# A change to a kernel

A Trainium2 kernel in raw Bass. Each change is traced through the code before it is run; then its result is given, and at the end why.

## The inputs

From the reference program:

~~~python
D_MODEL = 1024
BATCH = 1
SEQ = 256
DEPTH = 2
CHUNK = 64
HEAD_DIM = 64
ROT_DIM = HEAD_DIM // 4
ROPE_THETA = 500000.0
N_HEADS_A = 6
N_HEADS_B = 5
N_HEADS_C = 5
WIDTH_A = N_HEADS_A * HEAD_DIM
WIDTH_B = N_HEADS_B * HEAD_DIM
WIDTH_C = N_HEADS_C * HEAD_DIM
MIX_WIDTH = WIDTH_A + WIDTH_B + WIDTH_C
IDX_HEADS = 8
IDX_DIM = 64
TOPK_MAX = 256
PREV_CHUNKS = 8
BAND = (PREV_CHUNKS + 1) * CHUNK
REL_CLIP = 128
Q_BLOCK = 128
N_BRANCH = 3
FFN_HIDDEN = -(-8 * D_MODEL // (3 * 256)) * 256
RMS_EPS = 1e-6
FORGET_BIAS_LO = 2.0
FORGET_BIAS_HI = 6.0
SPLIT_SIZES = (WIDTH_A, WIDTH_A, WIDTH_A, IDX_HEADS * IDX_DIM, IDX_DIM, IDX_HEADS,
               3 * WIDTH_B, 3 * WIDTH_C, N_HEADS_C, N_BRANCH * D_MODEL)
IN_WIDTH = sum(SPLIT_SIZES)
N_MIXERS = 2
MOBA_HEADS = 16
MOBA_BLOCK = 256
MOBA_TOPK = 3
MOBA_Q_CHUNK = 32
DIL_GROUPS = ((128, 1), (512, 4), (2048, 16))
DIL_HEADS_PER_GROUP = 4
DIL_HEADS = DIL_HEADS_PER_GROUP * len(DIL_GROUPS)
DIL_BLOCK = 128
def setup_inputs(seed=0):
    out = dict(first_inputs(seed))
    for name, value in second_inputs(seed + 1).items():
        if name != "x":
            out[name + "_2"] = value
    return out
def setup_inputs(seed=0):
    import zlib
    import numpy as np
    out = dict(_drawn_inputs(seed))
    spreads = {}
    factors = {'ada_b': 3.32, 'norm1_g': 3.155}
    for name, (base, spread) in spreads.items():
        noise = np.random.default_rng([zlib.crc32(name.encode()), seed]).standard_normal(out[name].shape)
        drawn = base * np.exp(spread * noise) if base else spread * noise
        out[name] = __import__('jax').numpy.asarray(drawn.astype(out[name].dtype))
    for name, factor in factors.items():
        out[name] = (out[name] * factor).astype(out[name].dtype)
    return out
~~~

## The kernel

This version passes the check below. Parts that the changes do not touch are left out, as marked.

~~~python
from contextlib import ExitStack
import numpy as np
import concourse.bass as bass
from concourse import mybir
F32 = mybir.dt.float32
F32R = mybir.dt.float32r
I32 = mybir.dt.int32
ALU = mybir.AluOpType
ACT = mybir.ActivationFunctionType
AX_X = mybir.AxisListType.X
P = 128
S = 256
NT = S // P
D = 1024
KT = D // P
CW = 512
DEPTH = 2
DH = 64
# ... lines 19 to 75 left out
def constants():
# ... lines 77 to 93 left out
    at, cols = {}, 0
    for name, a in parts:
        at[name] = (cols, cols + a.shape[1])
# ... lines 97 to 100 left out
        self.sem, self.name, self.known, self.new = sem, name, book[0], book[1]
        self.count = 0
    def mark(self, event):
        self.count += 1
        self.new[self.name, event] = self.count
        return 1
    def at(self, event):
        return self.known[self.name, event] if self.known else 1
# ... lines 109 to 117 left out
            u["tiles"] = [[(k, (k - k0) // step)] for k in order]
# ... lines 119 to 122 left out
    def chunk(key, src, row0, ktiles, col0, ncols, steps=None):
# ... lines 124 to 128 left out
            u["tiles"] = [[(k0 + i, i)] for i in range(n)] if steps is None else steps[k0 // UNIT_K]
# ... lines 130 to 150 left out
        return dict(key=("ada", l, c), kind="ada", units=units, bank=FIRST_BANK.get((l, c), c % 2))
# ... lines 152 to 213 left out
        for cc, b in BRANCHES:
# ... lines 215 to 218 left out
        for cc in range(D // CW):
# ... lines 220 to 234 left out
        for cc in range(1 if l + 1 < DEPTH else 0, D // CW):
# ... lines 236 to 243 left out
        for cc in range(2):
# ... lines 245 to 249 left out
        for cc in range(2):
# ... lines 251 to 276 left out
def program(nc, ctx, dram, out, cat, book):
# ... lines 278 to 307 left out
    X, _ = place("x_rows", [P, NT, D])
    O, o_at = place("o_rows", [P, NT, D])
    HT, turned_at = place("turned", [P, KT, 2, S], F32R)
    SUM_LO, _ = place("sum_low", [P, 2, CW], F32R)
    ONES_R, _ = place("ones_rounded", [P, P], F32R)
    ONES = ONES_R[:, :].bitcast(F32)
    RAW, _ = place("raw_units", [P, NR, UNIT_K, CW])
    HI_, _ = place("hi_units", [P, NH, UNIT_K, CW], F32R)
    LO, _ = place("lo_units", [P, NH, UNIT_K, CW], F32R)
    VEC, _ = place("row_vectors", [P, NV, CW])
    PROJ, union = place("proj_rows", [P, NT, PROJ_W])
    GATES, gates_at = place("gate_rows", [P, NT, 3 * D])
    ADA_G, _ = place("ada_units", [P, NG, UNIT_K, CW], at=gates_at)
    ADA_P, _ = place("ada_units_3", [P, NPR, UNIT_K, CW], at=union)
    assert NPR * UNIT_K * CW <= NT * PROJ_W
    AT, _ = place("turned_wide", [P, DFF // P, 2, S], F32R, at=union)
    TG, _ = place("ffn_tanh", [P, 2, NT, CW], at=union + FFN // P * 2 * S * 4)
    RT, _ = place("mlp_relu", [P, 2, NT, CW], at=union + DFF // P * 2 * S * 4)
# ... lines 326 to 328 left out
    MOD, mod_at = place("mod_rows", [P, 6 * D], at=-(-one_end // 64) * 64)
    SUM_HI, _ = place("mod_rounded", [P, 6 * D], F32R, at=mod_at)
    ADA_U, _ = place("ada_units_4", [P, NU, UNIT_K, CW], at=mod_at + 6 * CW * 4)
    FIRST, _ = place("first_biases", [P, 4 * CW], at=turned_at + 4 * 2 * S * 4)
    free_at = [mod_at]
    def in_mod(name, shape):
        t, at = place(name, shape, at=free_at[0])
# ... lines 336 to 342 left out
    QKV, _ = place("qkv_rows", [P, NT, 3 * D], at=union)
    RTMP, _ = place("rotary_tmp", [P, 2, CW], at=union + DFF // P * 2 * S * 4)
# ... lines 345 to 348 left out
    SM, _ = place("scores", [P, 3, 3 * P])
# ... lines 350 to 352 left out
    WHOLE, _ = place("branch_turned", [P, 4, 2, S], F32R, at=o_at)
    MIXED, _ = place("mixed_turned", [P, 2, 2, S], F32R, at=mb_at)
    assert 4 * 2 * S * 4 <= NT * D * 4 and mb_at + 2 * 2 * S * 4 <= cm_at
    BT = [WHOLE[:, 0], WHOLE[:, 1], MIXED[:, 0], MIXED[:, 1], WHOLE[:, 2], WHOLE[:, 3]]
    ADA_M, _ = place("ada_units_2", [P, NC, UNIT_K, CW], at=pt_at)
    assert pt_at + NC * UNIT_K * CW * 4 <= cm_at + HC * 3 * P * 4
    n_early, n_const = cat["inv"][1], cat["dil0"][0]
    CON, _ = place("constants", [P, n_const])
    DILM, _ = place("dilated_masks", [P, 3, S], at=cm_at)
    SMALL, _ = place("small", [P, 420])
    SQ = SM[:, :, :].rearrange("p a b -> p (a b)")[:, 0:NT * CW].rearrange("p (t n) -> p t n", t=NT)
    POS, _ = place("positions_int", [P, NT], I32)
    RB, _ = place("rel_rows", [DEPTH * HB, 2 * REL + 1], at=cm_at)
    RE, _ = place("rel_extended", [DEPTH * HB, 3 * P], at=cm_at + 2048)
# ... lines 367 to 384 left out
    BANK = [ctx.enter_context(nc.psum_tensor(f"bank{i}", [P, CW], F32)) for i in range(8)]
    SB_ = (4, 5)
    TQ, TP = 6, 7
# ... lines 388 to 391 left out
    HALF = DIL_H // 2
# ... lines 393 to 406 left out
              "rows": [sem(f"ada_in_3_{i}") for i in range(NPR)], "upper": [sem(f"ada_in_4_{i}") for i in range(NU)],
# ... lines 408 to 421 left out
    drained = signal("drained")
# ... lines 423 to 425 left out
    rows = signal("rows")
    act_side = signal("act_side")
# ... lines 428 to 467 left out
    def freed_by(vec):
# ... lines 469 to 471 left out
        if what in ("norm1_g", "norm2_g"):
            return drained, ("ada", ix[0], ix[1] + (2 if what == "norm1_g" else 8))
        if what in ("ada_b", "b_in", "b_gate"):
            return drained, ({"ada_b": "ada", "b_in": "proj", "b_gate": "gate"}[what], *ix)
# ... lines 476 to 480 left out
    def _(sp):
        sp.dma_start(COND, dram["c"].rearrange("b (p k) -> (b p) k", p=P)).then_inc(c_in, 16)
        sp.dma_start(CON[:, 0:n_early], dram["constants"][:, 0:n_early]).then_inc(const_in, 16)
        for item in stream:
            if item["kind"] == "vec":
                n = item["index"]
                if n >= NV:
                    signal_, event = freed_by(vectors[n - NV])
                    sp.wait_ge(signal_.sem, signal_.at(event))
                (name, *ix), col0, ncols = item["src"]
                a = dram[name]
                row = (a[ix[0]:ix[0] + 1, :] if ix else a.rearrange("(a n) -> a n", a=1))[:, col0:col0 + ncols]
                sp.dma_start(VEC[:, n % NV, 0:ncols], row.to_broadcast([P, ncols])).then_inc(vec_in[n % NV], 16)
                continue
            old = item["evicts"]
            if old is not None and old["kind"] == "w":
                sp.wait_ge(lo_ready.sem, lo_ready.at((old["index"], old["n"] - 1)))
            elif old is not None:
                sp.wait_ge(ada_done_by(old).sem, ada_done_by(old).at(old["index"]))
# ... lines 500 to 506 stand in the diff
                    sp.dma_start(CON[:, n_early:n_const], dram["constants"][:, n_early:n_const]).then_inc(late_const_in, 16)
                if (l, c, i) == (0, 2, 2):
                    sp.dma_start(X[:, :, :], dram["x"][0].rearrange("(t p) d -> p t d", p=P)).then_inc(x_in, 16)
                src = dram["ada_w"][l].rearrange("(p k) n -> p k n", p=P)[:, i * UNIT_K:(i + 1) * UNIT_K, c * CW:(c + 1) * CW]
                sp.dma_start(ada_raw(item), src).then_inc(ada_in[item["home"]][item["slot"]], 16)
            else:
                if item["src"][0] == "tiles":
# ... lines 514 to 521 left out
                if key == dil_at:
                    sp.wait_ge(masked.sem, masked.at((DEPTH - 1, HI + HB + HC - 1)))
                    a0, b0 = cat["dil0"][0], cat["dil2"][1]
                    sp.dma_start(DILM[:, :, :], dram["constants"][:, a0:b0].rearrange("p (g k) -> p g k", g=3)).then_inc(dil_in, 16)
                sp.dma_start(RAW[:, item["slot"], 0:n, 0:ncols], a).then_inc(raw_in[item["slot"]], 16)
        for t in range(NT):
            if t == 0:
                sp.wait_ge(rows.sem, rows.at(("h", ("end2", 1), 0, 1)))
            else:
                sp.wait_ge(vec_used.sem, vec_used.at(("ln_mlp_b", 1, 1)))
            sp.dma_start(out[0, t * P:(t + 1) * P, :], X[:, t, :]).then_inc(out_in, 16)
        sp.wait_ge(out_in, 16 * NT)
    @block.gpsimd
    def _(pool):
        def gain_rows(half):
            pool.wait_ge(x_in, 16)
            g = vec_ready(pool, ("norm1_g", 0, half))
            cols = slice(half * CW, (half + 1) * CW)
# ... lines 540 to 544 left out
        def modulation_sum(u):
            pool.wait_ge(ada_in["mod"][0], 16 * (u["turn"] + 1))
            total = MOD[:, u["c"] * CW:(u["c"] + 1) * CW]
            for k in range(UNIT_K):
# ... lines 549 to 551 left out
                if kt:
                    ins.then_inc(pool_chain.sem, pool_chain.mark(("scaled", u["c"], kt)))
                    pool.wait_ge(pool_chain.sem, pool_chain.at(("scaled", u["c"], kt)))
# ... lines 555 to 561 left out
        def first_weights():
            n, n2 = HALF * NT, 2 * NT
# ... lines 564 to 569 left out
            pool.wait_ge(act_side.sem, act_side.at(("group_exp", 0)))
# ... lines 571 to 603 left out
    def _(pe):
        todo = [c for c in chunks]
        def pair_free(c):
            what, i, *half = c["before"]
            if half == [1] and what in ("wo", "mo") or c["before"] == ("ffo", 1, 1):
                pe.wait_ge(vec_used.sem, vec_used.at(("final_g", 1) if what == "ffo" else ({"wo": "ln_mix_b", "mo": "ln_mlp_b"}[what], i, 1)))
                return
            if what == "mit":
                pe.wait_ge(rows.sem, rows.at(("sum", i, half[0] + 1)))
# ... lines 613 to 618 stand in the diff
            else:
                pe.wait_ge(drained.sem, drained.at(c["before"]))
        def unit(c, i, A, tiles=range(NT), only=None, amid=None):
            u = c["units"][i]
            if i == 0 and tiles[0] == 0 and not only and c["before"] is not None:
                pair_free(c)
            s, w = u["index"] % NH, u["ncols"]
            nt = [(a, b) for tile in u["tiles"] for a, b in tile]
            pe.wait_ge(hi_ready.sem, hi_ready.at(u["index"]))
            for m, (a, b) in enumerate(nt):
                if only is not None and m != only:
# ... lines 630 to 643 left out
            elif i == len(c["units"]) - 1:
                ins.then_inc(product.sem, product.mark(("first tile", c["key"])))
        def tile_free(c, i):
            what, l, n = c["before"]
# ... lines 648 to 656 left out
            elif what == "fft":
                pe.wait_ge(drained.sem, drained.at(c["before"]))
# ... lines 659 to 677 left out
        def turned_product(key, between=None):
# ... lines 679 to 684 left out
        def ending(A, following=None):
# ... lines 686 to 726 left out
                    .then_inc(product.sem, product.mark(c["key"]))
                return
            pe.matmul(BANK[SB_[c["bank"]]][:, :], ONES[:, :], MOD[:, n * CW:(n + 1) * CW],
                      start=True, stop=True).then_inc(product.sem, product.mark(c["key"]))
# ... lines 731 to 770 left out
        def attention(tag, heads, src, weave, pipe, after=None):
# ... lines 772 to 810 left out
            for k in range(len(heads) + pipe["weigh"]):
                h = k - pipe["score"]
                if 0 <= h < len(heads) and h % 2 == 0:
# ... lines 814 to 817 left out
                    if h == 2 and heads[0]["kind"] != "I":
                        pe.wait_ge(drained.sem, drained.at(("qkv", tag[1], -(-3 * len(heads) * DH // CW) - 1)))
                    if h == 0 and heads[0]["kind"] == "I":
                        pe.wait_ge(drained.sem, drained.at(("ada", tag, (7, 9)[tag])))
# ... lines 822 to 830 left out
                if k < len(heads) and k % 2 == 0:
# ... lines 832 to 836 left out
                    if one["kind"] == "I" and one["h"] == 0:
                        pe.wait_ge(act_side.sem, act_side.at(("keys", tag)))
                    for what, at in (("q", 0), ("k", S))[:2 if with_k else 1]:
                        for t in range(NT):
                            cols = KEY2[:, t, :] if one[what] == two[what] else src[:, t, one[what]:one[what] + 2 * DH]
# ... lines 842 to 928 left out
            .then_inc(product.sem, product.mark(scale0["key"]))
        keep_running(1)
        for l in range(DEPTH):
# ... lines 932 to 973 left out
            def forget_products(l, c):
                if c == 0:
# ... lines 976 to 980 left out
                    pe.matmul(BANK[TP][:, HC:2 * HC], con("tri")[:, P:S], lf[:, 1, :], start=False, stop=True)\
                        .then_inc(forget.sem, forget.mark((l, "cols")))
                    return
                pe.wait_ge(rows.sem, rows.at(("forget cols", l) if c == 1 else ("forget mask", l, c - 2)))
# ... lines 985 to 994 left out
            ready = lambda g: (drained, ("branch", l, g // 2, "A"))
# ... lines 996 to 1009 left out
            first_turn = lambda l=l: turn_ffn(pe, turned, turned_lo, rows, drained, ("a", l), 0, CW // P, BANK, TQ, TP, O, con)
# ... lines 1011 to 1014 left out
        for i in range(2):
# ... lines 1016 to 1018 left out
            pe.wait_ge(drained.sem, drained.at(("qkv", i, -(-2 * len(heads) * DH // CW) - 1)))
# ... lines 1020 to 1028 left out
            first_turn = lambda i=i: turn_ffn(pe, turned, turned_lo, rows, drained, ("a2", i), 0, CW // P, BANK, TQ, TP, O, con)
# ... lines 1030 to 1053 left out
    def pair_banks(key):
        return [BANK[2 * by_key[key]["pair"] + t] for t in range(NT)]
    def tile_ready(e, key, t):
        if t == 0:
            e.wait_ge(product.sem, product.at(("first tile", key)))
# ... lines 1059 to 1062 left out
    def _(act):
# ... lines 1064 to 1075 left out
        def prep_chunk(key, ahead=NH):
            prep(last_unit[key] + 1 + ahead)
        def turn_hi(tag, A, ntiles=KT, order=None, part=slice(None)):
            for m, g in list(enumerate(order or range(-(-ntiles // 2))))[part]:
                n = min(2, ntiles - 2 * g)
                act.wait_ge(turned.sem, turned.at((tag, g)))
                act.activation(A[:, 2 * g:2 * g + n, 0, :], BANK[(TQ, TP)[m % 2]][:, 0:n * S].rearrange("p (k s) -> p k s", k=n),
                               ACT.Copy).then_inc(turned_hi.sem, turned_hi.mark((tag, g)))
        def first_hi(half):
            act.wait_ge(rows.sem, rows.at(("shift", half)))
            for g in (2 * half, 2 * half + 1):
                act.wait_ge(turned.sem, turned.at((("n1", 0), g)))
# ... lines 1088 to 1090 left out
                ins.then_inc(turned_hi.sem, turned_hi.mark((("n1", 0), g)))
        def turn_hi_ffn(tag, j, n):
            for t in range(NT):
                act.wait_ge(turned.sem, turned.at((tag, j, t)))
                act.activation(AT[:, 4 * j:4 * j + n, 0, t * P:(t + 1) * P], BANK[(TQ, TP)[t]][:, 0:n * P].rearrange("p (k s) -> p k s", k=n),
                               ACT.Copy).then_inc(turned_hi.sem, turned_hi.mark((tag, j, t)))
        def hidden_hi(tag, n, h):
            act.wait_ge(rows.sem, rows.at((tag, "hidden", n)))
            act.activation(AT[:, n, 0, :], h, ACT.Copy).then_inc(turned_hi.sem, turned_hi.mark((tag, "hidden", n)))
        def turn_hi_tile(tag, A, n):
            t, half = n // 2, n % 2
            act.wait_ge(turned.sem, turned.at((tag, "tile", n)))
            act.activation(A[:, 4 * half:4 * half + 4, 0, t * P:(t + 1) * P],
                           BANK[(TQ, TP)[n % 2]][:, :].rearrange("p (k s) -> p k s", k=4), ACT.Copy)\
                .then_inc(turned_hi.sem, turned_hi.mark((tag, "tile", n)))
        def squares(tag, half, event, tiles=range(NT), banks=None):
            signal_, name = event
            act.wait_ge(signal_.sem, signal_.at(name))
            if half:
                act.wait_ge(act_side.sem, act_side.at(("squares", tag, 0)))
            for t in tiles:
# ... lines 1112 to 1117 stand in the diff
            act.wait_ge(rows.sem, rows.at(("var", tag)))
            act.activation(dst, src, ACT.Sqrt, scale=scale, bias=con("eps")[:, eps:eps + 1])\
                .then_inc(act_side.sem, act_side.mark(("root", tag)))
        def across_norm(key, tag, rms, next_tag):
            m = min(SPLIT, len(by_key[key]["units"]))
            upto = last_unit[key] + 1 + NH - m
            prep(upto)
            if rms:
                act.wait_ge(act_side.sem, act_side.at(("squares", tag, 0)))
                for t in range(NT):
                    ins = act.activation(STAT[:, 4 + t:5 + t], STAT[:, t:t + 1], ACT.Identity, scale=1.0 / D, bias=con("eps")[:, 0:1])
                ins.then_inc(act_side.sem, act_side.mark(("half mean", tag)))
# ... lines 1130 to 1140 stand in the diff
                    prep(upto + min(m, 2 * t + half + 1))
                    if next_tag is not None:
                        turn_hi_tile(next_tag, HT, 2 * t + half)
        def pair_hi(l, h):
            p = (h - HI) // 2
            act.wait_ge(headed.sem, headed.at((l, h)))
            for part, lo, hi in pair_parts(p):
                ins = act.activation(part[lo:hi, 0, :], BANK[ONE["tp"][h - 1]][lo:hi, 0:S], ACT.Copy)
            ins.then_inc(turned_hi.sem, turned_hi.mark((("o", l), p)))
        def even_probs(tag, h):
            act.wait_ge(rows.sem, rows.at(("inverse sums", tag, h)))
            for m, cols in ((2 * h, slice(S, S + P)), (2 * h + 1, slice(0, S))):
                ins = act.activation(SM[:, h % N_SM, cols], SM[:, h % N_SM, cols], ACT.Copy, scale=RR[:, m:m + 1])
# ... lines 1154 to 1209 left out
        act.activation(CT, COND, ACT.Tanh, scale=0.5).then_inc(act_side.sem, act_side.mark("cond"))
# ... lines 1211 to 1216 left out
        for half in range(2):
            squares(("n1", 0), half, (act_side, "cond"))
        root(("n1", 0), RSTD, STAT[:, 0:NT], 0, 1.0 / D)
        for what, dst in (("sin", SIN), ("cos", COS)):
            act.wait_ge(rows.sem, rows.at(what))
            act.activation(dst, dst, ACT.Sin).then_inc(act_side.sem, act_side.mark(what))
# ... lines 1223 to 1225 left out
        for l in range(DEPTH):
# ... lines 1227 to 1233 left out
            for j in range(N_PROJ):
                prep_chunk(("proj", l, j))
                if j == 3:
# ... lines 1237 to 1240 left out
                    act.activation(KEY2.rearrange("p t (two d) -> p t two d", two=2),
                                   PROJ[:, :, KI:KI + DH].unsqueeze(2).to_broadcast([P, NT, 2, DH]), ACT.Copy)\
                        .then_inc(act_side.sem, act_side.mark(("keys", l)))
# ... lines 1244 to 1246 left out
            first = by_key[("gate", l, 0)]["units"][0]["index"]
            def gate_tanh(j, l=l):
                act.wait_ge(drained.sem, drained.at(("gate", l, j)))
                act.activation(GATES[:, :, j * CW:(j + 1) * CW], GATES[:, :, j * CW:(j + 1) * CW], ACT.Tanh, scale=0.5)\
                    .then_inc(act_side.sem, act_side.mark(("gate", l, j)))
            def weave(k, l=l):
                if k == 1:
                    act.wait_ge(rows.sem, rows.at(("nabs", l)))
                    act.activation(ZE, ZA, ACT.Exp).then_inc(act_side.sem, act_side.mark(("ze", l)))
                if k == 2:
                    act.wait_ge(rows.sem, rows.at(("zu", l)))
                    act.activation(ZL, ZU, ACT.Ln).then_inc(act_side.sem, act_side.mark(("zl", l)))
                if k == 4:
                    for h in range(HB):
                        act.wait_ge(bias_in[h], 16 * (l + 1))
                    act.activation(MB[0:CHUNK, :, 0:CHUNK], con("band")[0:CHUNK, S - CHUNK:S].unsqueeze(1).to_broadcast([CHUNK, HB, CHUNK]), ACT.Copy)\
                        .then_inc(act_side.sem, act_side.mark(("bias mask", l)))
                prep(first + k + 4)
# ... lines 1265 to 1267 left out
            for cc, b in BRANCHES[2:-1]:
                prep_chunk(("branch", l, cc, b), 3)
            turn_hi(("y", l), AT, part=slice(0, 1))
            prep_chunk(("branch", l, 1, "B"))
            turn_hi(("y", l), AT, part=slice(1, 2))
            prep_chunk(("branch", l, 1, "A"))
            turn_hi(("y", l), AT, part=slice(2, 3))
# ... lines 1275 to 1281 stand in the diff
            for t in range(NT):
                ins = act.activation(TG[:, 0, t, :], banks[t][:, :], ACT.Tanh, scale=0.5)
            ins.then_inc(act_side.sem, act_side.mark(("tg", l, 0)))
            prep_chunk(("ffu", l, 0))
            for n in range(CW // P, FFN // P):
                prep_chunk(("fft", l, n), NH - 1)
                if n == CW // P:
                    turn_hi_ffn(("a", l), 0, CW // P)
                gate, up = (tile_product(act, ("fft", l, n), 0), pair_banks(("fft", l, n))[1]) if l == 0 else (BANK[TQ], BANK[TP])
                if l:
                    act.wait_ge(rows.sem, rows.at(("gate tile", l, n)))
                act.activation(TGN[:, n % 2, 0, :], gate[:, 0:S], ACT.Tanh, scale=0.5)\
                    .then_inc(act_side.sem, act_side.mark(("tg", l, n)))
                prep_chunk(("fft", l, n))
# ... lines 1296 to 1302 stand in the diff
            for j in range(-(-3 * len(heads) * DH // CW)):
                prep_chunk(("qkv", i, j))
            def weave(k, i=i):
                if not i:
                    return
                if k in (HALF + TWO[1]["score"], DIL_H + TWO[1]["score"]):
                    s = k // DIL_H
                    act.wait_ge(rows.sem, rows.at(("group_max", s)))
                    part = MX[:, s * HALF * NT:(s + 1) * HALF * NT]
                    act.activation(part, part, ACT.Exp, scale=-1.0).then_inc(act_side.sem, act_side.mark(("group_exp", s)))
# ... lines 1313 to 1323 left out
            banks = product_ready(act, ("mi", i, 0))
            for t in range(NT):
                ins = act.activation(RT[:, 0, t, :], banks[t][:, :], ACT.Relu)
            ins.then_inc(act_side.sem, act_side.mark(("relu", i, 0)))
            for n in range(CW // P, DFF // P, 2):
# ... lines 1329 to 1331 left out
                for m in (n, n + 1):
                    act.wait_ge(rows.sem, rows.at(("sum", i, m)))
                    act.activation(RTN[:, m % 4, :], BANK[(TQ, TP)[m % 2]][:, 0:S], ACT.Relu).then_inc(act_side.sem, act_side.mark(("relu tile", i, m)))
# ... lines 1335 to 1339 left out
    def _(dve):
        v = nc.vector
        step = [0]
        def link(ins):
            step[0] += 1
            ins.then_inc(chain.sem, chain.mark(step[0]))
            dve.wait_ge(chain.sem, step[0])
        def tell(ins, signal_, event):
            ins.then_inc(signal_.sem, signal_.mark(event))
            dve.wait_ge(signal_.sem, signal_.at(event))
        def say(ins, event):
            tell(ins, rows, event)
# ... lines 1352 to 1365 left out
        def ada_upto(n):
            while ada_done[0] < len(ada_units) and ada_units[ada_done[0]][0] < n:
# ... lines 1368 to 1372 left out
                cols = slice(u["c"] * CW, (u["c"] + 1) * CW)
# ... lines 1374 to 1398 left out
        def ada_drain(key):
            _, l, c = key
            cols = slice(c * CW, (c + 1) * CW)
# ... lines 1402 to 1405 left out
            if name is None:
                tell(v.tensor_tensor(MOD[:, cols], bank[:, :], b, ALU.add), drained, key)
# ... lines 1408 to 1410 left out
            tell(v.scalar_tensor_tensor(MOD[:, cols], bank[:, :], 1.0, g, ALU.add, ALU.mult), drained, key)
        order = [c["key"] for c in chunks]
        def before(key):
# ... lines 1414 to 1423 left out
        def turn_lo(tag, A, ntiles=KT, order=None, part=slice(None)):
            for m, g in list(enumerate(order or range(-(-ntiles // 2))))[part]:
                n = min(2, ntiles - 2 * g)
                dve.wait_ge(turned_hi.sem, turned_hi.at((tag, g)))
                tell(v.tensor_tensor(A[:, 2 * g:2 * g + n, 1, :], BANK[(TQ, TP)[m % 2]][:, 0:n * S].rearrange("p (k s) -> p k s", k=n),
                                A[:, 2 * g:2 * g + n, 0, :].bitcast(F32), ALU.subtract),
                    turned_lo, (tag, g))
        def turn_lo_ffn(tag, j, n):
            for t in range(NT):
                dve.wait_ge(turned_hi.sem, turned_hi.at((tag, j, t)))
                tell(v.tensor_tensor(AT[:, 4 * j:4 * j + n, 1, t * P:(t + 1) * P], BANK[(TQ, TP)[t]][:, 0:n * P].rearrange("p (k s) -> p k s", k=n),
                                AT[:, 4 * j:4 * j + n, 0, t * P:(t + 1) * P].bitcast(F32), ALU.subtract),
                    turned_lo, (tag, j, t))
        def hidden_lo(tag, n, h):
            dve.wait_ge(turned_hi.sem, turned_hi.at((tag, "hidden", n)))
            tell(v.tensor_tensor(AT[:, n, 1, :], h, AT[:, n, 0, :].bitcast(F32), ALU.subtract), turned_lo, (tag, "tile", n))
        def both_parts(to, bank):
            return v.tensor_reduce(to, bank[:, :].rearrange("p (two s) -> p s two", two=2), AX_X, ALU.add)
        def turn_lo_tile(tag, A, n):
            t, half = n // 2, n % 2
            dve.wait_ge(turned_hi.sem, turned_hi.at((tag, "tile", n)))
# ... lines 1445 to 1455 stand in the diff
            say(v.tensor_tensor(STAT[:, 0:NT], STAT[:, 0:NT], STAT[:, 2:2 + NT], ALU.add), ("var", tag))
            dve.wait_ge(act_side.sem, act_side.at(("root", tag)))
            link(v.reciprocal(RR[:, 0:NT], RSTD))
        def first_rows(half):
            cols = slice(half * CW, (half + 1) * CW)
            scale = ("ada", 0, 2 + half)
            dve.wait_ge(gained.sem, gained.at(half))
            bank = product_ready(dve, scale)[0]
            for t in range(NT):
                ins = v.scalar_tensor_tensor(O[:, t, cols], bank[:, :], RR[:, t:t + 1], O[:, t, cols], ALU.mult, ALU.mult)
            say(ins, ("h", ("n1", 0), half))
            ada_drained.append(scale)
        def first_shift(half):
            shift = ("ada", 0, half)
            bank = product_ready(dve, shift)[0]
            say(v.tensor_copy(SHIFT[:, 4 * half:4 * half + 4], bank[:, 4 * half:4 * half + 4]), ("shift", half))
            ada_drained.append(shift)
        def first_lo(half):
            for g in (2 * half, 2 * half + 1):
                dve.wait_ge(turned_hi.sem, turned_hi.at((("n1", 0), g)))
# ... lines 1476 to 1479 left out
        def across_norm(take, norm, next_tag):
# ... lines 1481 to 1483 left out
            if next_tag is not None:
# ... lines 1485 to 1487 left out
            if next_tag is not None:
                turn_lo_tile(next_tag, HT, 1)
            norm(1)
            if next_tag is not None:
                turn_lo_tile(next_tag, HT, 2)
                turn_lo_tile(next_tag, HT, 3)
        def reciprocal_root(tag, t):
            dve.wait_ge(act_side.sem, act_side.at(("root", (tag, t))))
            link(v.reciprocal(RR[:, t:t + 1], RSTD[:, t:t + 1]))
        def across_rms(key, gain, factor, tag, coef, shift, next_tag):
            def take(t, step):
                if step == 0:
# ... lines 1500 to 1517 stand in the diff
                                                   MOD[:, shift + half * CW:shift + (half + 1) * CW], ALU.mult, ALU.add),
                            ("h", tag, t, half))
                        continue
                    g = vec_ready(dve, ("final_g", half))
                    ins = v.scalar_tensor_tensor(X[:, t, cols], bank[:, :], RR[:, t:t + 1], g, ALU.mult, ALU.mult)
                    if t:
                        vec_free(("final_g", half), ins)
                    else:
                        say(ins, ("h", tag, t, half))
            across_norm(take, norm, next_tag)
        def vec_free(name, ins):
            tell(ins, vec_used, name)
        def attention(tag, heads, mask_of, weave, pipe, outputs, late=None):
# ... lines 1531 to 1540 left out
            for k in range(len(heads) + pipe["weigh"]):
# ... lines 1542 to 1547 left out
                if 0 <= h < len(heads):
                    hd = heads[h]
                    if hd["kind"] == "I":
                        dve.wait_ge(act_side.sem, act_side.at(("keys", tag)))
# ... lines 1552 to 1591 left out
        dve.wait_ge(act_side.sem, act_side.at("cond"))
# ... lines 1593 to 1630 left out
        for l in range(DEPTH):
# ... lines 1632 to 1659 left out
            for j in range(N_PROJ):
# ... lines 1661 to 1664 left out
                banks = product_ready(dve, key)
# ... lines 1666 to 1668 left out
                tell(ins, drained, key)
                if j == 0:
                    if l == 0:
                        dve.wait_ge(act_side.sem, act_side.at("cos"))
# ... lines 1673 to 1683 left out
            def log_forget(step, l=l):
                if step == 0:
                    dve.wait_ge(act_side.sem, act_side.at(("ze", l)))
# ... lines 1687 to 1690 left out
                else:
                    dve.wait_ge(act_side.sem, act_side.at(("zl", l)))
# ... lines 1693 to 1700 left out
            first = by_key[("gate", l, 0)]["units"][0]["index"]
# ... lines 1702 to 1707 left out
            def weave(k, l=l):
# ... lines 1709 to 1712 left out
                if k == 3:
                    dve.wait_ge(forget.sem, forget.at((l, "cols")))
# ... lines 1715 to 1721 left out
                if k == HI:
                    dve.wait_ge(act_side.sem, act_side.at(("bias mask", l)))
            def late(k, pair_out, l=l):
# ... lines 1725 to 1728 left out
                if u > 0 and u % 4 == 0:
                    key = ("gate", l, u // 4 - 1)
                    b = vec_ready(dve, ("b_gate", l, u // 4 - 1))
                    banks = product_ready(dve, key)
                    j = u // 4 - 1
                    v.tensor_tensor(GATES[:, 0, j * CW:(j + 1) * CW], banks[0][:, :], b, ALU.add)
                    tell(v.tensor_tensor(GATES[:, 1, j * CW:(j + 1) * CW], banks[1][:, :], b, ALU.add), drained, key)
# ... lines 1736 to 1748 left out
            def branch_out(cc, b, l=l):
                n = "ABC".index(b)
                key = ("branch", l, cc, b)
                banks = product_ready(dve, key)
                j = (n * D + cc * CW) // CW
                dve.wait_ge(act_side.sem, act_side.at(("gate", l, j)))
                made = [GATES[:, t, 2 * D + cc * CW:2 * D + (cc + 1) * CW] for t in range(NT)]
                for t in range(NT):
                    g = GATES[:, t, j * CW:(j + 1) * CW]
                    ins = v.scalar_tensor_tensor(made[t] if b == "C" else banks[t][:, :], g, 1.0, banks[t][:, :], ALU.add, ALU.mult)
                if b == "C":
                    tell(ins, drained, key)
                    return
                link(ins)
                for t in range(NT):
                    ins = v.tensor_tensor(made[t], made[t], banks[t][:, :], ALU.add)
                tell(ins, drained, key)
            attention(l, heads_one(), mask_of, weave, ONE, pair_lo, late)
            branch_out(1, "C")
            branch_out(0, "B")
            branch_out(0, "A")
            branch_out(1, "B")
# ... lines 1771 to 1777 stand in the diff
                for t in range(NT):
# ... lines 1779 to 1791 stand in the diff
            banks = product_ready(dve, kg)
            dve.wait_ge(act_side.sem, act_side.at(("tg", l, 0)))
            for t in range(NT):
                ins = v.scalar_tensor_tensor(TG[:, 0, t, :], TG[:, 0, t, :], 1.0, banks[t][:, :], ALU.add, ALU.mult)
            tell(ins, drained, kg)
            after(kg)
            before(ku)
            banks = product_ready(dve, ku)
            for t in range(NT):
                ins = v.scalar_tensor_tensor(O[:, t, 0:CW], TG[:, 0, t, :], 0.5, banks[t][:, :], ALU.mult, ALU.mult)
            tell(ins, drained, ku)
            after(ku)
            for n in range(CW // P, FFN // P):
                key = ("fft", l, n)
                g, u = (bank[:, 0:S] for bank in (pair_banks(key) if l == 0 else (BANK[TQ], BANK[TP])))
# ... lines 1807 to 1809 left out
                if l:
                    say(both_parts(g, tile_product(dve, key, 0)), ("gate tile", l, n))
                if n > CW // P:
                    hidden_lo(("a", l), n - 1, pair_banks(("fft", l, n - 1))[1][:, 0:S] if l == 0 else u)
                if n < FFN // P - 1:
                    before(key)
                dve.wait_ge(act_side.sem, act_side.at(("tg", l, n)))
                link(v.scalar_tensor_tensor(tg, tg, 1.0, g, ALU.add, ALU.mult))
                if l:
                    tell(both_parts(u, tile_product(dve, key, 1)), drained, key)
                else:
                    tile_product(dve, key, 1)
                say(v.scalar_tensor_tensor(u, tg, 0.5, u, ALU.mult, ALU.mult), (("a", l), "hidden", n))
                after(key)
# ... lines 1824 to 1830 stand in the diff
        def residual(key):
            banks = product_ready(dve, key)
            for t in range(NT):
                ins = v.scalar_tensor_tensor(banks[t][:, :], X[:, t, 0:CW], ALPHA, banks[t][:, :], ALU.mult, ALU.add)
            link(ins)
            for t in range(NT):
                ins = v.bn_stats(stats[:, t, 0, :], banks[t][:, :])
            tell(ins, drained, key)
        def across_ln(key, tag, names, next_tag):
            g_name, b_name, i = names
            def take(t, step):
                if step == 0:
                    bank = tile_ready(dve, key, t)
                    link(v.scalar_tensor_tensor(bank[:, :], X[:, t, CW:2 * CW], ALPHA, bank[:, :], ALU.mult, ALU.add))
                else:
                    link(v.bn_stats(stats[:, t, 1, :], pair_banks(key)[t][:, :]))
            def norm(t):
                say(v.bn_aggr(MV[:, 2 * t:2 * t + 2], STAT[:, 12 * t:12 * t + 12]), ("var", (tag, t)))
                for half in range(2):
                    xs = X[:, t, half * CW:(half + 1) * CW]
# ... lines 1851 to 1866 left out
        for i in range(2):
# ... lines 1868 to 1870 left out
            for j in range(-(-w // CW)):
                key = ("qkv", i, j)
                n = min(CW, w - j * CW)
                banks = product_ready(dve, key)
# ... lines 1875 to 1890 left out
                tell(ins, drained, key)
# ... lines 1892 to 1895 left out
            else:
                dve.wait_ge(dil_in, 16)
                n2 = 2 * NT
                def raw_output(h, hd, bank):
                    dve.wait_ge(headed.sem, headed.at((("two", 1), h)))
                    to, made = O[:, :, hd["o"]:hd["o"] + DH], bank[:, 384:512].rearrange("p (t d) -> p t d", t=NT)
# ... lines 1902 to 1917 left out
                def group_weights():
                    dve.wait_ge(exped.sem, exped.at((("two", 1), DIL_H - 1)))
                    dve.wait_ge(act_side.sem, act_side.at(("group_exp", 1)))
# ... lines 1921 to 1961 left out
            dve.wait_ge(act_side.sem, act_side.at(("relu", i, 0)))
# ... lines 1963 to 1965 left out
            for n in range(CW // P, DFF // P, 2):
                key = ("mit", i, n)
                for m in (n, n + 1):
# ... lines 1969 to 1974 left out
                    dve.wait_ge(act_side.sem, act_side.at(("relu tile", i, m)))
# ... lines 1976 to 1979 left out
def turn_ffn(pe, turned, turned_lo, rows, drained, tag, j, n, BANK, TQ, TP, O, con):
    signal_, event = (drained, ("ffu", tag[1], j)) if tag[0] == "a" else (rows, (*tag, j))
# ... lines 1982 to 2004 left out
def in_tiles(inputs):
    out = {}
    for name, to in (("w_ffn_in", "w_ffn_tiles"), ("mlp_w_in_2", "mlp_w_tiles_2")):
        w = np.asarray(inputs[name])
        tiles = w.reshape(w.shape[0], KT, P, -1, P).transpose(0, 3, 2, 1, 4)
# ... lines 2010 to 2022 left out
~~~

## The check

Each version is built for the chip and then run in the instruction-level simulator with its race detector on. The run must end, and the outputs must be finite and agree with the reference within bounds. A version can fail by a data race, a semaphore race, a deadlock, NaN or inf, wrong values, a read of memory that it has not written, or a refusal by the build. The simulator fills memory that was never written with NaN and refuses most reads of bytes that still belong to an earlier tile. The race detector takes semaphore waits and drains, with what follows from them, as order. Queue order serves between TensorE's matmuls and transposes, except in the row-tile case below; on another engine it does not order a compute instruction's write after an earlier compute instruction's read, whatever the distance. It also counts as data races, when nothing orders them, two engines on one PSUM bank and 32-partition quadrant, reads included; two matmuls from different row tiles of one tiling mode into one bank and quadrant; and two Pool instructions in which different Q7 cores both read or both write the same 16 partitions, the cores being counted from each operand's start partition. A wait on an engine's compute instruction covers its earlier compute instructions. Most reads of SBUF or PSUM bytes last written under another tensor's name are refused, padding included.

## Change 1, to the kernel above

~~~diff
--- before.py
+++ after.py
@@ -500,7 +500,7 @@
             if item["kind"] == "ada":
                 l, c, i = item["l"], item["c"], item["i"]
                 if (l, c, i) == (1, 6, 0):
-                    sp.wait_ge(drained.sem, drained.at(("ffo", 0, 1)))
+                    sp.wait_ge(drained.sem, drained.at(("ffo", 0, 1, 1)))
                 if (l, c, i) in ((0, 10, 0), (1, 10, 0)):
                     sp.wait_ge(unit_used.sem, unit_used.at(last_unit["branch", l, 1, "B"]))
                 if (l, c, i) == (0, 4, 0):
@@ -613,6 +613,10 @@
                 return
             if what == "fft" and i == 0:
                 pe.wait_ge(turned_lo.sem, turned_lo.at((("a", 0), "tile", half[0])))
+                return
+            if what in ("wout", "ffo") and half == [1]:
+                pe.wait_ge(drained.sem, drained.at((*c["before"], 1)))
+                pe.wait_ge(act_side.sem, act_side.at(("kept", ("n2", i) if what == "wout" else ("n1", i + 1), 1, 1)))
                 return
             if c["before"][0] == "mi":
                 pe.wait_ge(rows.sem, rows.at(("a2", *c["before"][1:])))
@@ -1112,6 +1116,10 @@
                 ins = act.activation(SQ[:, t, :], banks[t][:, :] if banks else X[:, t, half * CW:(half + 1) * CW], ACT.Square,
                                      accum_out=STAT[:, 2 * half + t:2 * half + t + 1])
             ins.then_inc(act_side.sem, act_side.mark(("squares", tag, half) if len(tiles) == NT else ("squares", tag, half, *tiles)))
+        def keep_rows(tag, half, banks, tiles):
+            for t in tiles:
+                act.activation(X[:, t, half * CW:(half + 1) * CW], banks[t][:, :], ACT.Copy)\
+                    .then_inc(act_side.sem, act_side.mark(("kept", tag, half, t)))
         def bring_root_table(tag):
             act.activation(NMR[:, 0:1], con("eps")[:, 0:1], ACT.Sqrt).then_inc(act_chain.sem, act_chain.mark(("table", tag)))
         def root(tag, dst, src, eps, scale):
@@ -1130,11 +1138,14 @@
             bring_root_table(tag)
             for t in range(NT):
                 if rms:
-                    squares(tag, 1, (rows, ("x", key, t)), (t,), pair_banks(key) if tag == "final" else None)
+                    squares(tag, 1, (rows, ("x", key, t)), (t,), pair_banks(key))
                     act.wait_ge(act_side.sem, act_side.at(("half mean", tag)))
                     act.wait_ge(act_side.sem, act_side.at(("squares", tag, 1, t)))
                     act.activation(RSTD[:, t:t + 1], STAT[:, 2 + t:3 + t], ACT.Sqrt, scale=1.0 / D, bias=STAT[:, 4 + t:5 + t])\
                         .then_inc(act_side.sem, act_side.mark(("root", (tag, t))))
+                    if tag != "final":
+                        act.wait_ge(drained.sem, drained.at((*key, t)))
+                        keep_rows(tag, 1, pair_banks(key), (t,))
                 else:
                     root((tag, t), RSTD[:, t:t + 1], MV[:, 2 * t + 1:2 * t + 2], 1, 1.0)
                 for half in range(2):
@@ -1275,7 +1286,8 @@
             prep_chunk(("branch", l, 1, "A"), NH + 1)
             turn_hi(("y", l), AT, part=slice(3, 4))
             prep_chunk(("wout", l, 0))
-            squares(("n2", l), 0, (drained, ("wout", l, 0)))
+            squares(("n2", l), 0, (drained, ("wout", l, 0)), banks=pair_banks(("wout", l, 0)))
+            keep_rows(("n2", l), 0, pair_banks(("wout", l, 0)), range(NT))
             across_norm(("wout", l, 1), ("n2", l), True, ("n2", l))
             prep_chunk(("ffg", l, 0))
             banks = product_ready(act, ("ffg", l, 0))
@@ -1296,7 +1308,9 @@
                 hidden_hi(("a", l), n, up[:, 0:S])
             following = ("n1", l + 1) if l + 1 < DEPTH else "final"
             prep_chunk(("ffo", l, 0))
-            squares(following, 0, (drained, ("ffo", l, 0)), banks=pair_banks(("ffo", l, 0)) if l + 1 == DEPTH else None)
+            squares(following, 0, (drained, ("ffo", l, 0)), banks=pair_banks(("ffo", l, 0)))
+            if l + 1 < DEPTH:
+                keep_rows(following, 0, pair_banks(("ffo", l, 0)), range(NT))
             across_norm(("ffo", l, 1), following, True, following if l + 1 < DEPTH else ("x", 0))
         for i in range(2):
             heads = heads_two(i)
@@ -1445,11 +1459,6 @@
             part = A[:, 4 * half:4 * half + 4, :, t * P:(t + 1) * P]
             tell(v.tensor_tensor(part[:, :, 1, :], BANK[(TQ, TP)[n % 2]][:, :].rearrange("p (k s) -> p k s", k=4),
                                  part[:, :, 0, :].bitcast(F32), ALU.subtract), turned_lo, (tag, "tile", n))
-        def scaled(half, coef, tiles=range(NT), to=None):
-            for t in tiles:
-                cols = slice(half * CW, (half + 1) * CW)
-                ins = v.tensor_tensor(to[t][:, :] if to else O[:, t, cols], X[:, t, cols], MOD[:, coef + half * CW:coef + (half + 1) * CW], ALU.mult)
-            link(ins)
         def root_of_squares(tag):
             for half in range(2):
                 dve.wait_ge(act_side.sem, act_side.at(("squares", tag, half)))
@@ -1500,18 +1509,16 @@
                     bank = tile_ready(dve, key, t)
                     link(v.scalar_tensor_tensor(bank[:, :], bank[:, :], factor, MOD[:, gain + CW:gain + 2 * CW], ALU.mult, ALU.mult))
                     return
-                bank, xs = pair_banks(key)[t][:, :], X[:, t, CW:2 * CW]
-                say(v.tensor_tensor(bank if coef is None else xs, xs, bank, ALU.add), ("x", key, t))
+                bank = pair_banks(key)[t][:, :]
+                say(v.tensor_tensor(bank, X[:, t, CW:2 * CW], bank, ALU.add), ("x", key, t))
             def norm(t):
                 first, second = pair_banks((*key[:2], 0))[t], pair_banks(key)[t]
                 if coef is not None:
-                    ins = v.tensor_tensor(second[:, :], X[:, t, CW:2 * CW], MOD[:, coef + CW:coef + 2 * CW], ALU.mult)
-                    if t:
-                        tell(ins, drained, key)
-                    else:
-                        link(ins)
+                    dve.wait_ge(act_side.sem, act_side.at(("squares", tag, 1, t)))
+                    ins = v.tensor_tensor(BANK[TP][:, :], second[:, :], MOD[:, coef + CW:coef + 2 * CW], ALU.mult)
+                    tell(ins, drained, (*key, t))
                 reciprocal_root(tag, t)
-                for half, bank in ((0, first), (1, second)):
+                for half, bank in ((0, first), (1, second if coef is None else BANK[TP])):
                     cols = slice(half * CW, (half + 1) * CW)
                     if coef is not None:
                         say(v.scalar_tensor_tensor(O[:, t, cols], bank[:, :], RR[:, t:t + 1],
@@ -1771,7 +1778,7 @@
             turn_lo(("y", l), AT, part=slice(0, 2))
             branch_out(1, "A")
             turn_lo(("y", l), AT, part=slice(2, 4))
-            def add_to_x(key, gain, factor, coef):
+            def add_to_x(key, gain, factor, tag, coef):
                 cc = key[-1]
                 before(key)
                 banks = product_ready(dve, key)
@@ -1779,13 +1786,15 @@
                     ins = v.scalar_tensor_tensor(banks[t][:, :], banks[t][:, :], factor, MOD[:, gain + cc * CW:gain + (cc + 1) * CW], ALU.mult, ALU.mult)
                 link(ins)
                 for t in range(NT):
-                    xs = X[:, t, cc * CW:(cc + 1) * CW]
-                    ins = v.tensor_tensor(banks[t][:, :] if coef is None else xs, xs, banks[t][:, :], ALU.add)
+                    ins = v.tensor_tensor(banks[t][:, :], X[:, t, cc * CW:(cc + 1) * CW], banks[t][:, :], ALU.add)
                 tell(ins, drained, key)
                 after(key)
                 if coef is not None:
-                    scaled(cc, coef, to=banks)
-            add_to_x(("wout", l, 0), 2 * D, 0.5, 4 * D)
+                    for t in range(NT):
+                        dve.wait_ge(act_side.sem, act_side.at(("kept", tag, cc, t)))
+                        ins = v.tensor_tensor(banks[t][:, :], banks[t][:, :], MOD[:, coef + cc * CW:coef + (cc + 1) * CW], ALU.mult)
+                    link(ins)
+            add_to_x(("wout", l, 0), 2 * D, 0.5, ("n2", l), 4 * D)
             across_rms(("wout", l, 1), 2 * D, 0.5, ("n2", l), 4 * D, 3 * D, ("n2", l))
             kg, ku = ("ffg", l, 0), ("ffu", l, 0)
             before(kg)
@@ -1824,7 +1833,7 @@
             hidden_lo(("a", l), FFN // P - 1, pair_banks(("fft", l, FFN // P - 1))[1][:, 0:S] if l == 0 else BANK[TP][:, 0:S])
             more = l + 1 < DEPTH
             following = ("n1", l + 1) if more else "final"
-            add_to_x(("ffo", l, 0), 5 * D, 1.0, D if more else None)
+            add_to_x(("ffo", l, 0), 5 * D, 1.0, following, D if more else None)
             across_rms(("ffo", l, 1), 5 * D, 1.0, following, D if more else None, 0,
                        following if more else ("x", 0))
         stats = STAT.rearrange("p (t c s) -> p t c s", t=NT, c=2)
~~~

### Trace

1. Hunks in order.
- SP: the load of ada unit (1,6,0) waits on `drained ("ffo",0,1,1)`.
- PE `pair_free`: chunks following ("wout"/"ffo", i, 1) wait on `drained (*before, 1)` and `act_side ("kept", tag, 1, 1)`.
- ACT: new `keep_rows` copies a bank to `X[:, t, half]` and marks "kept".
- ACT `across_norm`: half-1 squares read the pair banks; after the root come a wait on `drained (*key, t)` and `keep_rows`.
- ACT: half-0 squares for wout and ffo read banks, then `keep_rows`.
- DVE: `scaled` removed.
- DVE `take`: the sum X + bank goes into the bank.
- DVE `norm`: waits for the squares, writes second × MOD into `BANK[TP]` (bank 7), marks `drained (*key, t)`, reads `BANK[TP]` for half 1.
- DVE `add_to_x`: sum into the banks; scaling in place after "kept".

2. Event names. `drained ("wout", l, 1)` and `("ffo", 0, 1)` are no longer marked. The SP wait now names ("ffo",0,1,1), which `norm(1)` marks for key ("ffo",0,1), where coef = D. In `pair_free`, ("ffo",1,1) returns in the first branch, so the new branch meets ffo only with i = 0 and tag ("n1",1). That equals `following` for l = 0, and it is not "final", so "kept" is marked. For wout, ("n2", i) is marked for both layers. Whether `tile_free` or other left-out lines look up the old names cannot be seen.

3. Half 0, key ("wout",0,0), banks b0 and b1.
- DVE scales the banks, links, writes X + bank into them, and tells `drained key`.
- ACT waits on that, squares b0 and b1, then copies b0 to X[:,0,0:512] and b1 to X[:,1,0:512]. DVE's read of those X bytes lies before `drained key`, so the overwrite is ordered.
- DVE t = 0 waits for ("kept",tag,0,0), which covers both earlier squares and the b0 copy, then writes b0. ACT may be reading b1 meanwhile, a different bank.
- DVE t = 1 waits for ("kept",tag,0,1). Half 0 closes on those two waits.
- Between the tell and those waits DVE runs `after(key)`, and ACT has only squares and copies to run, which wait on `drained key` alone. No cycle shows.

4. Half 1, the pair banks. `take` step 1 says ("x", key, t), and ACT squares `second` after it. DVE `norm(t)` reads `second` only after ("squares", tag, 1, t). ACT's copy of `second` waits on `drained (*key, t)`, which follows that read. With coef set, DVE does not touch `second` again, since half 1 now reads `BANK[TP]`. PE reuses the pair after ("kept", tag, 1, 1), which covers both ACT copies. DVE's read of X[:, t, 512:1024] precedes ("x", key, t), so the ACT write there is ordered. Operands are legal: each DVE instruction has one PSUM tensor input and fp32 writes, and ScalarE may read PSUM.

5. Deadlock question in `norm(t)`. ACT order: squares(t), root(t), wait for drained(*key,t), keep. DVE order: wait for squares(t), multiply, tell drained, wait for root(t). Root is issued before ACT's wait, and the DVE multiply needs only squares(t). For t = 1, squares(1) stands behind `turn_hi_tile` 0 and 1 and needs ("x", key, 1). The passing code already required root(1), later on the same queue, inside `norm(1)`, so the new wait asks for an earlier event at nearly the same place. No cycle.

6. Later readers of X. The next reader is `add_to_x` of ffo or of the next wout. It waits on its product, and PE has by then passed a wait covering ("kept", …,1,1) if the pair is reused in between. With many chunks between and two tile banks per pair in banks 0 to 3, that reuse is likely, though the `before` assignment is left out.

7. `BANK[TP]` as a new scratch. The transposes of `turn_hi_tile` n use `BANK[(TQ, TP)[n % 2]]`: n = 0 bank 6, n = 1 bank 7, n = 2 bank 6, n = 3 bank 7, with t = n // 2 and half = n % 2.
- `norm(0)`: writes bank 7, then half 1 reads it into O[:,0,512:1024] and says ("h",tag,0,1). Transpose n = 1 needs that O half, so it follows this read through the wait on ("h",tag,0,1), the natural producer event (PE's lines are left out).
- Printed DVE order: `turn_lo_tile(next_tag, HT, 1)`, then `norm(1)`. `turn_lo_tile` 1 waits on `turned_hi (tag,"tile",1)`, so ACT's read of bank 7 and PE's transpose 1 are done. Its own read of bank 7 ends in `tell`, which waits on itself. The write in `norm(1)` is therefore ordered after all three.
- Transpose n = 3 needs O[:,1,512:1024], said after DVE's read of bank 7 in `norm(1)`. Transpose n = 2 goes to bank 6, free since `turn_lo_tile` 0. This side closes.

8. Earlier users of bank 7 before the write in `norm(0)`.
- For wout: `turn_lo(("y", l), AT, part=slice(2, 4))`, m = 3, reads bank 7 on DVE after `turned_hi`, and ends in `tell`. This precedes `add_to_x`.
- For ffo with l = 0: the fft tiles use pair banks, and bank 7 was last read by `turn_lo_ffn` t = 1, after ACT's copy. Its call site is left out, but the ffo product needs those low parts.
- For ffo with l = 1, coef is None and bank 7 is not written.
- Does PE write bank 7 during the norm for another purpose, such as `keep_running` fillers or an ada product? Ada products go to `SB_ = (4, 5)`. The forget products run in attention. The bank that `keep_running` targets is in lines left out.

9. Values. Bank after `take` = X + factor·gate·product, which is the new X. Squares are taken on it, and ACT copies it unscaled to X: half 0 through the "kept" wait, half 1 because the scaled copy goes to bank 7. O = scaled × RR + shift as before. The squares formerly read the same sums from X, so the numbers agree. For "final", nothing is kept and `bank` is `second`, as in the passing code.

10. PE reuse of the half-0 pair. DVE reads `first` in `norm`, as it did before; its release is unchanged. ACT's reads of it precede DVE's scaling. The multiply marks ("ffo",0,1,1) at the same point in the DVE queue as the old event.

11. Weighing. No printed line shows a fault. The riskiest new access is the write of `BANK[TP]` in `norm(1)`, closed by `turn_lo_tile(next_tag, HT, 1)` with its wait on `turned_hi` and its `tell`. The remaining risk is an unseen PE use of bank 7, which would be a data race, or a lookup of a removed event name. The forecast is a pass.

Verdict before the run: it passes the check (chance of passing: 70 in 100).

### Result

The version passed the check.

## Why change 1 passed

A near version failed with a data race:

~~~text
PsumBankConflict: PSUM bank conflict (core 0): Activation READ(bank2) and the earlier DVE READ(bank2) both use PSUM bank 2, partitions 0-31, and nothing orders them: the earlier instruction is DVE instruction #379 and engine Activation is only synchronized with DVE instructions through #378.
Prior Instruction I-15780 : DVE TensorTensor wait:S[rows]>=38 out=[dt.float32@bank7_set:[[512, 128], [1, 512]]] in=[dt.float32@bank2_set:[[512, 128], [1, 512]], dt.float32@mod_rows_65_set+4608:[[6144, 128], [1, 512]]] op=AluOpType.mult  update:S[drained]++1
[cut]
~~~

From that version to this one:

~~~diff
--- before.py
+++ after.py
@@ -1515,4 +1515,5 @@
                 first, second = pair_banks((*key[:2], 0))[t], pair_banks(key)[t]
                 if coef is not None:
+                    dve.wait_ge(act_side.sem, act_side.at(("squares", tag, 1, t)))
                     ins = v.tensor_tensor(BANK[TP][:, :], second[:, :], MOD[:, coef + CW:coef + 2 * CW], ALU.mult)
                     tell(ins, drained, (*key, t))
~~~

The change leaves the new residual sum in PSUM, so one bank gains readers on two engines. After `say(..., ("x", key, t))`, ScalarE squares `pair_banks(key)[t]`, and VectorE's `norm(t)` reads the same bank, `second`, to write `BANK[TP]`. Both are released by that one event.

The rule comes from the Trainium skill, "PSUM — Partial Sum Buffer": two engines on one bank and quadrant at once collide, read against read included. The check counts this as a data race.

The line that keeps it right is `dve.wait_ge(act_side.sem, act_side.at(("squares", tag, 1, t)))`, placed before the multiply. The order becomes ScalarE square, VectorE multiply, ScalarE `keep_rows`, the last held by the wait on `drained (*key, t)`.

The near version lacks that wait. Its message names I-15780, which reads bank2, writes bank7 and reads `mod_rows` at +4608 = 4·1024 + 512, that is `coef + CW` for a wout key. Bank 2 = 2·1 + 0 gives t = 0. ScalarE is synchronized through #378, one short of #379. The message as shown does not name the Activation read, but the printed code leaves only the square: `keep_rows` and everything after it on ScalarE stand behind the wait on the multiply's own `drained` increment, which covers #379.

The original kernel needed no such wait: with `coef` set, both engines read `X` in SBUF. A chip run of either version: not run.

The trace in hindsight. Step 4 decided it: "DVE `norm(t)` reads `second` only after ("squares", tag, 1, t)", the very wait the near version lacks. Step 11 ranked the `BANK[TP]` write as riskiest instead.

Step 6 rested on a guess about pair reuse and banks 0 to 3. Printed lines close it: VectorE's later waits on `act_side ("tg", l, 0)` and `("gate", l, j)` cover the earlier `keep_rows` copies. Steps 2, 7 and 8 leaned on left-out lines (old event names, TensorE's transpose waits, `keep_running`, the `turn_lo_ffn` call). The pass settles, for the simulator, that no removed name broke the build and no unseen use of bank 7 conflicted.

To carry over. When a change moves a value from SBUF into a PSUM bank that ScalarE and VectorE both read, list every access to that bank and check that a semaphore wait orders each cross-engine pair, read against read included. Two readers released by the same event are not ordered with each other.
